# A change to a kernel

A Trainium2 kernel in Tile. Each change is traced through the code before it is run; then its result is given, and at the end why.

## The inputs

From the reference program:

~~~python
D_MODEL = 1024
BATCH = 1
SEQ = 1024
DEPTH = 2
N_META = 16
HEAD_DIM = 64
A_Q_HEADS = D_MODEL // HEAD_DIM
A_KV_HEADS = A_Q_HEADS // 4
IDX_HEADS = 8
IDX_DIM = 64
B_HEADS = D_MODEL // HEAD_DIM
D_FF = 4 * D_MODEL
BLOCK = 128
TOPK_MAX = 256
ROPE_THETA = 10000.0
EPS = 1e-6
N_A = DEPTH // 2
N_B = DEPTH - N_A
A_Q_W = A_Q_HEADS * HEAD_DIM
A_KV_W = A_KV_HEADS * HEAD_DIM
IDX_Q_W = IDX_HEADS * IDX_DIM
A_SPLITS = (A_Q_W, A_Q_W + A_KV_W, A_Q_W + 2 * A_KV_W,
            A_Q_W + 2 * A_KV_W + IDX_Q_W, A_Q_W + 2 * A_KV_W + IDX_Q_W + IDX_DIM)
A_IN_W = A_SPLITS[-1] + IDX_HEADS
B_W = B_HEADS * HEAD_DIM
KV_IN_W = 2 * B_W + B_HEADS
kernel_name = "yoco_dsa_fox_hybrid"
_drawn_inputs = setup_inputs
def setup_inputs(seed: int = 0) -> dict:
    key = jax.random.key(seed)
    ks = jax.random.split(key, 18)
    def dense(k, shape, fan_in, scale=1.0):
        return jax.random.normal(k, shape, jnp.float32) * (scale * fan_in ** -0.5)
    def gain(k, shape):
        return 1.0 + 0.02 * jax.random.normal(k, shape, jnp.float32)
    kv_kv = dense(ks[11], (D_MODEL, 2 * B_W), D_MODEL)
    kv_f = dense(ks[17], (D_MODEL, B_HEADS), D_MODEL, 0.25)
    return {
        "x": jax.random.normal(ks[0], (BATCH, SEQ, D_MODEL), jnp.float32),
        "meta_tokens": jax.random.normal(ks[1], (N_META, D_MODEL), jnp.float32),
        "attn_norm": gain(ks[2], (DEPTH, D_MODEL)),
        "mlp_norm": gain(ks[3], (DEPTH, D_MODEL)),
        "mlp_w1": dense(ks[4], (DEPTH, D_MODEL, D_FF), D_MODEL),
        "mlp_w2": dense(ks[5], (DEPTH, D_FF, D_MODEL), D_FF),
        "a_w_in": dense(ks[6], (N_A, D_MODEL, A_IN_W), D_MODEL),
        "a_q_gain": gain(ks[7], (N_A, HEAD_DIM)),
        "a_k_gain": gain(ks[8], (N_A, HEAD_DIM)),
        "a_w_out": dense(ks[9], (N_A, A_Q_W, D_MODEL), A_Q_W),
        "kv_norm": gain(ks[10], (D_MODEL,)),
        "kv_w": jnp.concatenate([kv_kv, kv_f], axis=1),
        "kv_f_bias": jax.random.uniform(ks[12], (B_HEADS,), jnp.float32, 1.0, 4.0),
        "kv_k_gain": gain(ks[13], (HEAD_DIM,)),
        "b_w_q": dense(ks[14], (N_B, D_MODEL, B_W), D_MODEL),
        "b_q_gain": gain(ks[15], (N_B, HEAD_DIM)),
        "b_w_out": dense(ks[16], (N_B, B_W, D_MODEL), B_W),
    }
def setup_inputs(seed=0):
    import zlib
    import numpy as np
    out = dict(_drawn_inputs(seed))
    spreads = {}
    factors = {'attn_norm': 3.578,
     'a_q_gain': 8.0,
     'a_k_gain': 8.0,
     'kv_norm': 8.0,
     'kv_k_gain': 8.0,
     'b_q_gain': 8.0}
    for name, (base, spread) in spreads.items():
        noise = np.random.default_rng([zlib.crc32(name.encode()), seed]).standard_normal(out[name].shape)
        drawn = base * np.exp(spread * noise) if base else spread * noise
        out[name] = __import__('jax').numpy.asarray(drawn.astype(out[name].dtype))
    for name, factor in factors.items():
        out[name] = (out[name] * factor).astype(out[name].dtype)
    return out
~~~

## The kernel

This version passes the check below. Parts that the changes do not touch are left out, as marked.

~~~python
import math
from contextlib import ExitStack
from itertools import islice
import concourse.bass as bass
import concourse.tile as tile
from concourse import mybir
from concourse.masks import make_identity
from concourse._compat import with_exitstack
F32 = mybir.dt.float32
F32R = mybir.dt.float32r
I32 = mybir.dt.int32
AF = mybir.ActivationFunctionType
OP = mybir.AluOpType
PSUM = bass.MemoryType.PSUM
P = 128
D = 1024
NK = D // P
SEQ = 1024
NMETA = 16
T = SEQ + NMETA
NB = SEQ // P
NW = NB + 1
HD = 64
AH = 16
# ... lines 25 to 28 left out
EPS = 1e-6
# ... lines 30 to 33 left out
CH_A = ((0, 348), (348, 346), (694, 346))
CH_Q = ((NMETA, 342), (NMETA + 342, 342), (NMETA + 684, 340))
CH_B = ((NMETA, 512), (NMETA + 512, 512))
CH_V = ((0, NMETA + 256), (NMETA + 256, 256), (NMETA + 512, 256), (NMETA + 768, 256))
SQW = 348
HMAX = T // 2
# ... lines 40 to 42 left out
ROPE_POOL = tuple(f"q{i}" for i in range(8)) + ("k0", "k1")
# ... lines 44 to 47 left out
L = [NMETA + P * (b + 1) for b in range(NB)]
# ... lines 49 to 55 left out
WIN = [(0, NMETA)] + [(NMETA + P * b, P) for b in range(NB)]
VWIN = [(P * b, P) for b in range(NB)] + [(SEQ, NMETA)]
# ... lines 58 to 83 left out
def trunk(ctx: ExitStack, tc: tile.TileContext, x, meta_tokens, attn_norm, mlp_norm, mlp_w1, mlp_w2,
          a_w_in, a_q_gain, a_k_gain, a_w_out, kv_norm, kv_w, kv_f_bias, kv_k_gain,
# ... lines 86 to 89 left out
    cst = ctx.enter_context(tc.tile_pool(name="cst", bufs=1))
    psum = {}
    def open_banks(name, sizes=None):
        psum.pop("wide", None)
        psum["n"] = sizes or {"ps": 4, "pt": 3, "po": 1, "pw": 2}
        psum["p"] = tc.alloc_tile_pool(name=name, bufs=1, space=PSUM, reuse_waits="tile")
    open_banks("psa", {"ps": 2, "pw": 3})
    wp = ctx.enter_context(tc.tile_pool(name="wp", bufs=2))
    big = ctx.enter_context(tc.tile_pool(name="big", bufs=1))
    n_ps = [0]
    def wide():
        n_ps[0] += 1
        return psum["p"].tile([P, 1024], F32, tag="pw", name=f"ps{n_ps[0]}", bufs=psum["n"].get("pw", 2))
    def bank(tag="ps"):
        if tag == "ps" and "wide" in psum:
            if not psum["wide"]:
                t = wide()
                psum["wide"] += [t[:, 512:], t[:, 0:512]]
            return psum["wide"].pop()
        n_ps[0] += 1
        tag = tag if tag in psum["n"] else "ps"
        return psum["p"].tile([P, 512], F32, tag=tag, name=f"ps{n_ps[0]}", bufs=psum["n"][tag])
    nc.scalar.preload_act_table_set("natural_log_exp_and_others")
    ident = cst.tile([P, P], F32, name="ident")
    make_identity(nc, ident)
# ... lines 115 to 123 left out
    nc.vector.memset(ones, -0.5 / D)
    eps = cst.tile([P, 1], F32, name="eps")
    nc.vector.memset(eps, EPS)
    gains = cst.tile([P, 6], F32, name="gains")
    G_AQ, G_AK, G_BK, G_BQ = (gains[:, i:i + 1] for i in range(4))
    ng = cst.tile([P, 4, NK], F32, name="ng")
    def copy(dst, src, scale=1.0):
        nc.scalar.activation(dst, src, AF.Copy, scale=scale)
    def f32(ap):
        return ap.bitcast(F32)
    def split(hi, lo, src, pool=False):
        copy(hi, src)
        (nc.gpsimd if pool else nc.vector).tensor_tensor(lo, src, f32(hi), OP.subtract)
    n_w = [0]
    def w_tiles():
        n_w[0] += 1
        i = n_w[0]
        return (wp.tile([P, NK, P], F32, tag="wr", name=f"wr{i}"), wp.tile([P, NK, P], F32R, tag="wh", name=f"wh{i}"),
                wp.tile([P, NK, P], F32R, tag="wl", name=f"wl{i}"))
    def weights(w, c0, n, r0=0, gain=None, pool=False):
        raw, wh, wl = w_tiles()
        nc.sync.dma_start(raw[:, :, 0:n], w[r0:r0 + D, c0:c0 + n].rearrange("(k p) m -> p k m", p=P))
        if gain is not None:
            nc.gpsimd.tensor_tensor(raw[:, :, 0:n], raw[:, :, 0:n],
                                    gain.rearrange("p (k o) -> p k o", o=1).to_broadcast([P, NK, n]), OP.mult)
        split(wh[:, :, 0:n], wl[:, :, 0:n], raw[:, :, 0:n], pool)
        return wh, wl
    def wide_weights(w, c0, gain=None):
        out_ = []
        for half in range(2):
            raw, wh, wl = (t.rearrange("p k m -> p (k m)").rearrange("p (k m) -> p k m", k=NK // 2) for t in w_tiles())
            nc.sync.dma_start(raw, w[half * 512:half * 512 + 512, c0:c0 + 256].rearrange("(k p) m -> p k m", p=P))
            if gain is not None:
                g = gain[:, 4 * half:4 * half + 4]
                nc.gpsimd.tensor_tensor(raw, raw, g.rearrange("p (k o) -> p k o", o=1).to_broadcast([P, NK // 2, 256]),
                                        OP.mult)
            split(wh, wl, raw)
            out_.append((wh, wl))
        return out_
    def gemm(w, c0, n, xh, xl, chunks, evac, r0=0, gain=None, pool=False):
        wh, wl = weights(w, c0, n, r0, gain, pool)
        outs = [bank("pt" if n_w[0] % 2 else "ps") for _ in chunks]
        for k in range(NK):
            for j, (a, b) in enumerate(((wh, xh), (wh, xl), (wl, xh))):
                for o, (s, m) in zip(outs, chunks):
                    nc.tensor.matmul(o[0:n, 0:m], a[:, k, 0:n], b[:, k, s:s + m],
                                     start=(k == 0 and j == 0), stop=(k == NK - 1 and j == 2))
            if k == NK - 1:
                evac([(o, s, m) for o, (s, m) in zip(outs, chunks)])
            yield
    def gemm_c(w, c0, n, xh, xl, chunks, evac, gain=None, pool=False, fine=False):
        wh, wl = weights(w, c0, n, 0, gain, pool)
        post = None
        for s, m in chunks:
            o = bank()
            for k in range(NK):
                for j, (a, b) in enumerate(((wh, xh), (wh, xl), (wl, xh))):
                    nc.tensor.matmul(o[0:n, 0:m], a[:, k, 0:n], b[:, k, s:s + m],
                                     start=(k == 0 and j == 0), stop=(k == NK - 1 and j == 2))
                if fine and k in (2, 5):
                    if post is not None:
# ... lines 185 to 187 left out
            if post is not None:
                post()
            post = evac(o, s, m)
            yield
        if post is not None:
            post()
    def gemm_v(w, c0, xh, xl, evac, gain=None):
        ws = wide_weights(w, c0, gain)
        for t, (t0, n) in enumerate(VWIN):
            o = bank()
            for half, (wh, wl) in enumerate(ws):
                for k in range(NK // 2):
                    for j, (a, b) in enumerate(((xh, wh), (xl, wh), (xh, wl))):
                        nc.tensor.matmul(o[0:n, 0:256], a[:, 4 * half + k, t0:t0 + n], b[:, k, :],
                                         start=(half == 0 and k == 0 and j == 0),
                                         stop=(half == 1 and k == NK // 2 - 1 and j == 2))
            evac(t, n, o)
            yield
    def weave(*gs):
        live = [[g[0], g[1], 0, g[2] if len(g) > 2 else 1.0] for g in gs]
# ... lines 208 to 212 left out
    def run(g):
        for _ in g:
            pass
    def pump(g, n):
        for _ in range(n):
            if next(g, "end") == "end":
                return False
        return True
    def chain(*gs):
        for g in gs:
            yield from g
    def newton(y, v, y2):
        nc.vector.scalar_tensor_tensor(y2, v, -0.5 * EPS, y2, OP.add, OP.mult)
        nc.vector.scalar_tensor_tensor(y, y2, 1.5, y, OP.add, OP.mult)
    def rsqrt_small(v, y, y2):
        nc.scalar.activation(y2, v, AF.Ln)
        nc.scalar.activation(y, y2, AF.Exp, scale=-0.5)
        nc.vector.tensor_tensor(y2, y, y, OP.mult)
        nc.vector.tensor_tensor(y2, y2, v, OP.mult)
        nc.vector.tensor_scalar(y2, y2, -0.5, 1.5, OP.mult, OP.add)
        nc.vector.tensor_tensor(y, y, y2, OP.mult)
    n_hn = [0]
    HWID = SQW
    def head_norm(hp, o, s, m, gain, dst, sqt, nb, ee=None):
        n_hn[0] += 1
        i = n_hn[0]
        src = o[:, 0:m]
        sq = sqt[:, 0:m]
        nc.scalar.activation(sq, src, AF.Square)
        return lambda: head_norm_rest(hp, i, src, sq, s, m, gain, dst, nb, ee)
    def head_norm_rest(hp, i, src, sq, s, m, gain, dst, nb, ee):
        ss = bank("pt" if ee is None else "ps")
        nc.tensor.matmul(ss[:, 0:m], sel, sq, start=True, stop=True)
        v = ss[:, 0:m]
        ln = hp.tile([P, HWID], F32, tag="ln", name=f"ln{i}", bufs=1)[:, 0:m]
        y = hp.tile([P, HWID], F32, tag="y", name=f"y{i}", bufs=1)[:, 0:m]
        if ee is None:
            nc.scalar.activation(ln, v, AF.Ln, bias=eps, scale=-2.0)
        else:
            vs = sq
            nc.vector.tensor_tensor(vs, v, ee[:, s:s + m], OP.add)
            nc.scalar.activation(ln, vs, AF.Ln, scale=-2.0)
        nc.scalar.activation(y, ln, AF.Exp, scale=-0.5)
        if ee is None:
            nc.scalar.activation(ln, y, AF.Square)
            nc.vector.scalar_tensor_tensor(ln, v, -0.5 * EPS, ln, OP.add, OP.mult)
        else:
            nc.gpsimd.tensor_tensor(ln, y, y, OP.mult)
            nc.vector.tensor_tensor(ln, vs, ln, OP.mult)
        nc.vector.scalar_tensor_tensor(y, ln, 1.5, y, OP.add, OP.mult)
        nc.vector.scalar_tensor_tensor(dst, src, gain, y, OP.mult, OP.mult)
    FULL = [P, NK, T]
    s3 = big.tile([P, IH, T], F32R, tag="A", name="qis")
    scb = big.tile(FULL, F32, tag="B", name="sc")
    sc = scb.rearrange("p k t -> p (k t)")
    spare = sc[:, SC_W:]
    eqb, rank = spare[:, 0:T], spare[:, T:2 * T]
    wi = spare[0:IH, T:2 * T]
    ajunk = spare[:, 2 * T:2 * T + L[6] // 2].bitcast(mybir.dt.bfloat16)
    sqa = spare[:, 2 * T + L[6] // 2:3 * T + L[6] // 2]
    bias0 = sqa
    def scs(b):
        return sc[:, SC_OFF[b]:SC_OFF[b] + L[b]]
    att_in = tc.alloc_tile_pool(name="att_in", bufs=1, reuse_waits="tile")
    tri = att_in.tile([P, P], F32, name="tri")
    nc.vector.memset(tri, 0.0)
    nc.gpsimd.affine_select(out=tri, in_=tri, pattern=[[-1, P]], compare_op=OP.is_ge, fill=NEG,
                            base=0, channel_multiplier=1)
    xst = att_in.tile([P, NW, AG, P], F32, tag="va", name="xst")
    ka = att_in.tile([P, AG // 2, T], F32, name="ka")
    s8 = att_in.tile([P, 3, NW * AH], F32, name="s8")
    xp = tc.alloc_tile_pool(name="xp", bufs=1, reuse_waits="tile")
    xh = xp.tile(FULL, F32R, name="xh")
    xl = xp.tile(FULL, F32R, name="xl")
# ... lines 287 to 289 left out
    gB, xsq = ka[:, 0, 0:D], ka[:, 1, 0:D]
    x_st = att_in.tile([P, NW, 4], F32, name="x_st")
    def prenorm():
        for t, (t0, n) in enumerate(WIN):
            xt = vaf[:, t % 4 * D:t % 4 * D + D]
            nc.sync.dma_start(xt[0:n], x_rows(t))
            if t == 0:
                nc.sync.dma_start(gB, attn_norm[0:1, :].to_broadcast([P, D]))
            ss, v, y, y2 = (x_st[0:n, t, i:i + 1] for i in range(4))
            nc.scalar.activation(xsq[0:n], xt[0:n], AF.Square, accum_out=ss)
            nc.scalar.activation(v, ss, AF.Ln, bias=eps[0:n], scale=1.0 / D)
            nc.scalar.activation(y, v, AF.Exp, scale=-0.5)
            nc.vector.tensor_scalar(v, ss, -0.5 / D, None, OP.mult)
# ... lines 303 to 305 left out
            pt = wide().rearrange("p (k q) -> p k q", k=NK)
            for k in range(NK):
                nc.tensor.transpose(pt[:, k, 0:n], xt[0:n, k * P:(k + 1) * P], ident[0:n, 0:n])
            split(xh[:, :, t0:t0 + n], xl[:, :, t0:t0 + n], pt[:, :, 0:n])
            yield
    w_in = a_w_in[0]
    with tc.tile_pool(name="inw", bufs=2, reuse_waits="tile") as iw:
        rc = iw.tile([P, T], F32, name="rc", bufs=1)
        rs = iw.tile([P, T], F32, name="rs", bufs=1)
        def rope(src, dst, rows, name, s, m):
            rot = iw.tile([P, HWID], F32, tag="rot", name=f"rot{name}_{s}", bufs=3)[0:rows, 0:m]
            src, c, sn = src[0:rows, 0:m], rc[0:rows, s:s + m], rs[0:rows, s:s + m]
            for q in range(0, rows, 32):
                o = q ^ 32
                nc.sync.dma_start(rot[q:q + 32], src[o:o + 32])
            nc.gpsimd.tensor_tensor(rot, rot, sn, OP.mult)
            nc.gpsimd.tensor_tensor(src, src, c, OP.mult)
            (nc.gpsimd if name in ROPE_POOL else nc.vector).tensor_tensor(dst, src, rot, OP.add)
        trifar = iw.tile([P, P], F32, name="trifar", bufs=1)
# ... lines 325 to 327 left out
        kih = iw.tile([P, T], F32R, name="kih", bufs=1)
        kil = iw.tile([P, T], F32R, name="kil", bufs=1)
        wsg = iw.tile([P, NB, IH], F32, name="wsg", bufs=1)
        wab = iw.tile([P, NB, IH], F32, name="wab", bufs=1)
        def raw_tile(name, s):
            return iw.tile([P, HWID], F32, tag="raw", name=f"raw_{name}_{s}", bufs=5)
        def ends(s):
            return s == CH_A[-1][0]
        def ki_evac(o, s, m):
            raw = raw_tile("ki", s)
            cs = slice(s, s + m)
            copy(raw[0:HD, 0:m], o[0:HD, 0:m])
            copy(wi[:, cs], o[HD:HD + IH, 0:m])
            rope(raw, raw[0:HD, 0:m], HD, "ki", s, m)
            split(kih[0:HD, cs], kil[0:HD, cs], raw[0:HD, 0:m])
# ... lines 343 to 346 left out
            def post():
                wt = bank("pt")
                for b in bs:
                    t0 = NMETA + P * b
                    nc.tensor.transpose(wt[:, b * IH:b * IH + IH], wi[:, t0:t0 + P], ident[0:IH, 0:IH])
                wv = wt[:, b0 * IH:b1 * IH].rearrange("p (b h) -> p b h", h=IH)
                sg, ab = wsg[:, b0:b1], wab[:, b0:b1]
                nc.vector.tensor_scalar(sg, wv, 0.0, 2.0, OP.is_ge, OP.mult)
                nc.vector.tensor_scalar(sg, sg, -1.0, None, OP.add)
                nc.vector.scalar_tensor_tensor(ab, wv, IH ** -0.5 * HD ** -0.5, sg, OP.mult, OP.mult)
            return post
        def qi_evac(mi):
            def evac(o, s, m):
                raw = raw_tile(f"qi{mi}", s)
                copy(raw[:, 0:m], o[:, 0:m])
                rope(raw, raw[:, 0:m], P, f"qi{mi}", s, m)
                e, o = s3[:, 2 * mi, s:s + m], s3[:, 2 * mi + 1, s:s + m]
                r0, r1 = raw[0:HD, 0:m], raw[HD:P, 0:m]
                copy(e[0:HD], r0)
                copy(o[HD:P], r1)
                nc.vector.tensor_tensor(e[HD:P], r0, f32(e[0:HD]), OP.subtract)
                nc.vector.tensor_tensor(o[0:HD], r1, f32(o[HD:P]), OP.subtract)
            return evac
        def k_evac(mi):
            def evac(o, s, m):
                raw = raw_tile(f"k{mi}", s)
                rest = head_norm(iw, o, s, m, G_AK, raw[:, 0:m], sqa[:, s:], 1)
                def post():
                    rest()
                    rope(raw, ka[:, mi, s:s + m], P, f"k{mi}", s, m)
                return post
            return evac
        def v_evac(t, n, o):
            split(va[0:n, t, :, 0:HD], va[0:n, t, :, HD:P], o[0:n, 0:KW].rearrange("p (g d) -> p g d", d=HD))
        rqb, qas = [], []
        def q_evac(mi):
            def evac(o, s, m):
                raw = raw_tile(f"q{mi}", s)
                nc.scalar.activation(sqa[:, s:s + m], o[:, 0:m], AF.Square)
                copy(raw[:, 0:m], o[:, 0:m], G_AQ)
                if mi == 0 and s == 0:
                    qas.append(big.tile(FULL, F32, tag="A", name="qa"))
                rope(raw, qas[0][:, mi, s:s + m], P, f"q{mi}", s, m)
                if not ends(s):
                    return None
                def post():
                    for t, (t0, n) in enumerate(WIN):
                        nc.tensor.matmul(rqb[0][:, t * AH + 2 * mi:t * AH + 2 * mi + 2], sqa[:, t0:t0 + P], sel2,
                                         start=True, stop=True)
                return post
            return evac
        def scores(b):
            sb = scs(b)
            t0 = NMETA + P * b
            for h in range(IH):
                for cs in pairs_of(L[b]):
# ... lines 403 to 405 left out
                    for i, (s1, _) in enumerate(cs):
                        nc.tensor.matmul(o[:, i, 0:m], s3[:, h, t0:t0 + P], kih[:, s1:s1 + m], start=True, stop=False)
                        nc.tensor.matmul(o[:, i, 0:m], s3[:, h, t0:t0 + P], kil[:, s1:s1 + m], start=False, stop=True)
                    tm = o[:, 0:c, 0:m]
                    nc.scalar.activation(tm, tm, AF.Relu, scale=wab[:, b, h:h + 1])
                    dst = sb[:, s:s + c * m].rearrange("p (c q) -> p c q", c=c)
                    if h == 0:
                        nc.vector.tensor_scalar(dst, tm, wsg[:, b, h:h + 1], None, OP.mult)
                    else:
                        nc.vector.scalar_tensor_tensor(dst, tm, wsg[:, b, h:h + 1], dst, OP.mult, OP.add)
# ... lines 416 to 423 left out
        def count(b, dst, th, op):
            nc.vector.tensor_scalar(eqb[:, 0:L[b]], scs(b), th, None, op, OP.add, accum_out=dst[:, b:b + 1])
# ... lines 426 to 433 left out
        def threshold(b0, b1):
            bs = slice(b0, b1)
# ... lines 436 to 447 left out
            for bit in range(30, -1, -1):
                nxt = (1 << (bit - 1)) if bit else 0
                cf = cand[:, cur].bitcast(F32)
                for b in on_act:
                    nc.scalar.activation(ajunk[:, 0:L[b]], scs(b), AF.Sign, bias=cf[:, b:b + 1], scale=-1.0,
# ... lines 453 to 487 left out
        def a_gemm(c0, n, evac, chunks=CH_A, fine=False, pool=True):
            return gemm_c(w_in, c0, n, xh, xl, chunks, evac, pool=pool, fine=fine)
        QI = QW + 2 * KW
        def index(c):
            yield from a_gemm(QI + 512, HD + IH, ki_evac, CH_A[c:c + 1])
            for mi in range(IH // 2):
                yield from a_gemm(QI + mi * P, P, qi_evac(mi), CH_A[c:c + 1], pool=False)
        pre = prenorm()
        pump(pre, 4)
# ... lines 497 to 500 left out
        weave((index(2), 5), (chain(*[scores(b) for b in range(2, 5)]), 12))
        for i, g in enumerate((a_q_gain[0], a_k_gain[0], kv_k_gain, b_q_gain[0])):
            for half in range(2):
                nc.sync.dma_start(gains[HD * half:HD * half + HD, i:i + 1], g.rearrange("(p o) -> p o", o=1))
        va = att_in.tile([P, NW, AG, P], F32R, tag="va", name="va")
        nc.gpsimd.memset(f32(va[:, NB]), 0.0)
        weave((chain(*[scores(b) for b in range(5, NB)]), 12),
              (gemm_v(w_in, QW + KW, xh, xl, v_evac), 9))
        psum["p"].release()
        open_banks("psb")
        rqb.append(bank("po"))
        thr = threshold(2, NB)
        weave((islice(thr, 34), 34),
              (chain(*[a_gemm(QW + mi * P, P, k_evac(mi), fine=True) for mi in range(2)],
# ... lines 515 to 517 left out
        nc.vector.tensor_scalar(rv, rqb[0][:, 0:NW * AH], EPS, None, OP.add)
        rsqrt_small(rv, ry, ry2)
# ... lines 520 to 522 left out
        nc.vector.memset(bias0[:, 0:NMETA], 0.0)
        nc.vector.tensor_copy(bias0[:, NMETA:L[0]], tri)
# ... lines 525 to 528 left out
    for i, g in enumerate((mlp_norm[0], mlp_norm[1], kv_norm, attn_norm[1])):
        nc.sync.dma_start(ng[:, i, :], g.rearrange("(k p) -> p k", p=P), allow_slow_non_contiguous=True)
    with tc.tile_pool(name="atw", bufs=2, reuse_waits="tile") as aw:
        ks1 = aw.tile([P, AG, 2, T - KA], F32R, name="ks1", bufs=1)
        pbuf = [aw.tile([P, T], F32, name=f"pb{i}", bufs=1) for i in range(8)]
        pm = aw.tile([NMETA, AH * NMETA + P], F32, name="pm", bufs=1)
# ... lines 535 to 537 left out
        thm = aw.tile([NMETA, 2, AH * NMETA], F32R, name="thm", bufs=1)
        qsm = aw.tile([P, AH, NMETA], F32R, name="qsm", bufs=1)
        qs_ = [aw.tile([P, AH, P], F32R, name=f"qs{i}", bufs=1) for i in range(2)]
        ks0 = aw.tile([P, AG, 2, KA], F32R, name="ks0", bufs=1)
        def k_stack(ks, s, e):
            for g in range(AG):
                p0_, p1_ = HD * (g % 2), HD * (g % 2) + HD
                o0, o1 = HD - p0_, P - p0_
                d = slice(s % KA, s % KA + e - s)
                split(ks[p0_:p1_, g, 0, d], ks[p0_:p1_, g, 1, d], ka[p0_:p1_, g // 2, s:e])
                nc.sync.dma_start(f32(ks[o0:o1, g, :, d]), f32(ks[p0_:p1_, g, :, d]))
        def q_stack(t0, qs):
            qb = qa[:, :, t0:t0 + qs.shape[-1]]
            copy(qs[0:HD, 0::2], qb[0:HD])
            copy(qs[HD:P, 1::2], qb[HD:P])
            eng = nc.vector if t0 < L[1] else nc.gpsimd
            eng.tensor_tensor(qs[HD:P, 0::2], qb[0:HD], f32(qs[0:HD, 0::2]), OP.subtract)
            eng.tensor_tensor(qs[0:HD, 1::2], qb[HD:P], f32(qs[HD:P, 1::2]), OP.subtract)
            return qs
        k_stack(ks0, 0, L[1])
        def pv_out(po, g, t0, n, name):
            pov = po[:, 0:4 * n].rearrange("p (i e q) -> p i e q", i=2, e=2)
            for c0, e in ((0, 0), (HD, 1)):
                dst = qa[c0:c0 + HD, 2 * g:2 * g + 2, t0:t0 + n]
                copy(dst, pov[HD - c0:P - c0, :, e])
                nc.vector.tensor_tensor(dst, dst, pov[c0:c0 + HD, :, e], OP.add)
        def meta_block():
            qs = q_stack(0, qsm)
            o = bank()
            M = NMETA
            for h in range(AH):
# ... lines 569 to 587 left out
            pt = bank()
# ... lines 589 to 605 left out
        def unit(b, g, qs, pr):
            n = L[b]
            bias = bias0 if b == 0 else scs(b)
# ... lines 609 to 628 left out
            for j in range(4):
# ... lines 630 to 638 left out
                if j % 2:
                    pair = slice(j - 1, j + 1)
                    for i in (j - 1, j):
                        nc.scalar.activation(pr[i][:, 0:n], pr[i][:, 0:n], AF.Exp, bias=nm[:, 1, i:i + 1],
                                             scale=-1.0, accum_out=nm[:, 2, i:i + 1])
# ... lines 644 to 652 left out
        def pv_stream(units):
            steps = [(b, g, pr, kb) for b, g, pr in units for kb in range(b + 2)]
            ths = {}
            def front(i):
                b, g, pr, kb = steps[i]
                c0 = P * kb
                rest = kb == b + 1
                rows, q0 = (NMETA, Q0) if rest else (P, 0)
                n = P - q0
                pt = bank("pt")
# ... lines 663 to 682 left out
            for i, (b, g, pr, kb) in enumerate(steps):
# ... lines 684 to 689 left out
                dst = po.rearrange("p (j q) -> p j q", j=4)[:, :, P - n:]
                src = th[0:rows, :, 0:4 * n].rearrange("p v (j q) -> p v j q", j=4)
# ... lines 692 to 722 left out
    ep = tc.alloc_tile_pool(name="ep", bufs=1, reuse_waits="tile")
    def mean_square(acc, chunks):
        for s, m in chunks:
            ss = bank()
            nc.tensor.matmul(ss[:, 0:m], ones, acc[:, s:s + m], start=True, stop=True)
            nc.vector.tensor_scalar(acc[:, s:s + m], ss[:, 0:m], -2.0, EPS, OP.mult, OP.add)
# ... lines 729 to 733 left out
    def normed(h, s0, H, half, gain, y, st, ops):
        a = s0 + half * H
        for j in range(4):
            for i in range(2):
                k = j + 4 * i
                dst = st[i][:, j, 0:H]
                nc.vector.scalar_tensor_tensor(dst, h[:, k, a:a + H], gain[:, k:k + 1], y[:, a:a + H], OP.mult, OP.mult)
                hi, lo = ops[i]
                split(hi[:, j], lo[:, j], dst)
            yield
    def project_out(att, w, h, s0, H, gain, resid, y, st, ops, name):
        pcs = pieces(H)
        with tc.tile_pool(name=f"op{name}", bufs=1, reuse_waits="tile") as op:
# ... lines 747 to 752 left out
            sq = ep.tile([P, 2, HMAX], F32, tag="sq", name=f"osq{name}")
            def out_evac(half, mi):
                a = s0 + half * H
                def evac(outs):
# ... lines 757 to 773 left out
            def rnorm(half):
                a = s0 + half * H
                q, t = sq[:, (NK - 1) % 2, 0:H], sq[:, NK % 2, 0:H]
                for s, m in pcs:
                    ss = bank("pt")[:, 0:m]
                    ln, yy, tt = q[:, s:s + m], y[:, a + s:a + s + m], t[:, s:s + m]
# ... lines 780 to 789 left out
            def part(half, mi):
                ah, al, _ = hl[half]
# ... lines 792 to 812 left out
    def x_transposed(spare):
        for t, (t0, n) in enumerate(WIN):
            xt = spare[:, t % 2 * D:t % 2 * D + D]
            nc.sync.dma_start(xt[0:n], x_rows(t))
            for c in range(2):
                pt = bank().rearrange("p (j q) -> p j q", j=4)
# ... lines 819 to 823 left out
    def mlp(att, w_out, h, layer, s0, H, tag, gain, resid, after):
# ... lines 825 to 828 left out
        with tc.tile_pool(name=f"st{layer}", bufs=1, reuse_waits="tile") as sp:
# ... lines 830 to 837 left out
            with tc.tile_pool(name=f"mlp{layer}", bufs=1, reuse_waits="tile") as mp, \
                    tc.tile_pool(name=f"psm{layer}", bufs=1, space=PSUM, reuse_waits="tile") as pm_:
# ... lines 840 to 854 left out
                def prepare(*os):
                    for o in os:
                        for j in range(4):
                            x1, x2, u = (st[i][:, j, 0:H] for i in range(3))
                            if o == S1:
                                nc.vector.tensor_tensor(u, u, y[:, b:b + H], OP.mult)
                                src = u
                            elif o == S2:
                                nc.vector.tensor_tensor(x1, u, x1, OP.subtract)
                                src = x1
                            elif o == S4:
                                nc.vector.tensor_tensor(x2, x2, x1, OP.subtract)
                                src = x2
                            elif o == S3:
# ... lines 869 to 871 left out
                                src = x1
                            else:
                                src = u
                            split(ops[o][0][:, j], ops[o][1][:, j], src)
                q11 = ep.tile([P, 2, HMAX], F32, tag="sq", name=f"q11_{layer}")
# ... lines 877 to 882 left out
                    g = wp.tile([P, 2, 4, P], F32R, tag=("wh", "wl")[i % 2], name=f"g{layer}_{i}", bufs=2)
# ... lines 884 to 886 left out
                def w_raw(n):
                    if n >= NPAIR:
                        n -= NPAIR
                        blk, m = n // 4, n % 4
                        src = w2[blk * D:blk * D + D, m * 256:m * 256 + 256].rearrange("(j t p) m -> t p j m", t=2, p=P)
                        n += NPAIR
                    else:
                        src = w1[:, n * 256:n * 256 + 256].rearrange("(t j p) m -> t p j m", t=2, p=P)
# ... lines 895 to 903 left out
                def product(t, g, x_, start, stop):
                    (wh, wl), (xh, xl) = g, x_
                    for j in range(4):
                        for v, (a, c) in enumerate(((wh, xh), (wh, xl), (wl, xh))):
                            for i, (o, m) in enumerate(pcs):
# ... lines 909 to 913 left out
                def out(n, o, src):
                    nc.sync.dma_start(rdr[n // 4, o, :, n % 4, :], src)
# ... lines 916 to 918 left out
                def add(dst, t):
                    nc.vector.tensor_tensor(dst, dst, pv(t), OP.add)
# ... lines 921 to 935 left out
                def refresh(n, o):
# ... lines 937 to 939 left out
                    nb = 3 if blk == 0 else 6
                    for hh in range(2):
                        k = 2 * ORDER.index(o) + hh
                        split(ops[o][0][:, 2 * hh:2 * hh + 2], ops[o][1][:, 2 * hh:2 * hh + 2], loads.pop((blk, k)))
                        if k + nb < 14:
                            fetch(blk, k + nb)
                def pair(n):
# ... lines 947 to 950 left out
                    def sums(k):
                        if k == 2:
                            t[1] = w_sum(n, b12, b11)
                        elif k == 3:
                            t[2] = w_sum(n, b22, t[1])
                        elif k == 5:
                            t[3] = w_sum(n, b22, b12)
                        elif k == 6:
# ... lines 959 to 971 left out
                    def p1():
                        product(a, op(0), ops[A11], True, False)
                        if up:
                            copy(sv(u1), pv(a))
# ... lines 976 to 993 left out
                    def p6():
                        c = t["c"]
                        product(a, op(3), ops[S2], False, False)
                        if up:
                            copy(sv(q(1)), pv(c))
                            copy(sv(q(0)), pv(a))
# ... lines 1000 to 1024 left out
                    def p4():
                        product(a, op(6), ops[A22], False, True)
                        if up:
# ... lines 1028 to 1033 left out
                            nc.scalar.activation(c21, c21, AF.Square)
                            nc.vector.tensor_tensor(s1, c21, u3, OP.add)
                            out(n, S1, s1)
                            nc.vector.tensor_tensor(s2, s1, u1, OP.subtract)
                            nc.vector.tensor_tensor(c21, u1, c21, OP.subtract)
                            out(n, S3, c21)
                            out(n, S2, s2)
                            nc.gpsimd.tensor_tensor(u2, u2, s2, OP.subtract)
# ... lines 1042 to 1052 left out
                t2 = op_tile(ep, "xl", f"opb{layer}", 2)
# ... lines 1054 to 1079 left out
        open_banks(f"ps{layer}")
# ... lines 1081 to 1083 left out
    def to_b(mp, accum, mi):
        if mi == 0:
            xb["acc"] = ep.tile([P, T], F32, tag="acc", name="acc1")
            nc.scalar.activation(xb["acc"], ht[:, mi], AF.Square)
        else:
            sq = ep.tile([P, T], F32, tag="sq", name=f"fsq{mi}")
            nc.scalar.activation(sq, ht[:, mi], AF.Square)
            nc.gpsimd.tensor_tensor(xb["acc"], xb["acc"], sq, OP.add)
        nc.sync.dma_start(hsp[:, mi, NMETA:], ht[:, mi, NMETA:])
    mlp(qa, a_w_out[0], ht, 0, 0, T // 2, "A", ng[:, 0], x_transposed, to_b)
    vb_ = xb["acc"]
    xb["h"] = big.tile(FULL, F32R, tag="A", name="xhb")
    xb["l"] = ep.tile(FULL, F32R, tag="xl", name="xlb")
    for k in range(NK):
        split(xb["h"][:, k], xb["l"][:, k], ht[:, k])
    xh, xl = xb["h"], xb["l"]
    cdr = tc.dram_tile([AH, T], F32, name="cdr")
    G_KV, G_ATT = ng[:, 2], ng[:, 3]
    with tc.tile_pool(name="bw", bufs=2, reuse_waits="tile") as bw:
        F0, F1 = 96, 112
        rt = bw.tile([P, 3, NW], F32, name="rt", bufs=1)
        rtok = rt[:, 1]
        cq = bw.tile([P, NB, AH], F32, name="cq", bufs=1)
        sqb = ep.tile([P, T], F32, tag="sq", name="sqb")
        z = bw.tile([P, T], F32, tag="kr", name="z")
        c8 = bw.tile([P, T], F32, tag="kr", name="c8")
        fb = bw.tile([P, 1], F32, name="fb", bufs=1)
        zz, cc, vv, yy = z[F0:F1], c8[F0:F1], vb_[F0:F1], sqb[F0:F1]
        def f_evac(outs):
            for o, s, m in outs:
                nc.vector.tensor_tensor(zz[:, s:s + m], o[F0:F1, 0:m], yy[:, s:s + m], OP.mult)
            nc.vector.tensor_scalar(zz, zz, fb[F0:F1], None, OP.add)
            nc.vector.scalar_tensor_tensor(cc, zz, -1.0, zz, OP.mult, OP.min)
            nc.scalar.activation(cc, cc, AF.Exp)
            nc.scalar.activation(cc, cc, AF.Ln, bias=1.0)
            nc.vector.scalar_tensor_tensor(zz, zz, 0.0, cc, OP.min, OP.subtract)
            nc.vector.tensor_tensor_scan(cc, zz, zz, 0.0, OP.add, OP.min)
            nc.vector.tensor_scalar(cc, cc, -8.0, None, OP.mult)
            nc.sync.dma_start(cdr, cc)
        def c_columns():
            ct = bank()
            for b in range(NB):
                t0 = NMETA + P * b
                nc.tensor.transpose(ct[:, b * AH:b * AH + AH], cc[:, t0:t0 + P], ident[F0:F1, F0:F1])
# ... lines 1128 to 1145 stand in the diff
            return sqb[:, i * SQW:i * SQW + SQW]
        def bk_evac(mi):
            def evac(o, s, m):
                if s == 0:
                    kr[mi] = bw.tile([P, T], F32, tag="kr", name=f"kr{mi}")
                return head_norm(bw, o, s, m, G_BK, kr[mi][:, s:s + m], sq_tile(), 2, vb_)
            return evac
        vst = {}
        def bv_evac(t):
            def evac(o, s, m):
                if s == 0:
                    vst[t] = bw.tile([P, NW, 2, P], F32R, tag="bvs", name=f"bvs{t}")
                    nc.gpsimd.memset(f32(vst[t][:, 0]), 0.0)
                raw = sqb[:, 2 * SQW:2 * SQW + m]
                copy(raw, o[:, 0:m])
                return lambda: v_rest(t, raw, s, m)
            return evac
        def v_rest(t, raw, s, m):
            pt = bank().rearrange("p (j q) -> p j q", j=4)
            ws = [(w, t0, n) for w, (t0, n) in enumerate(WIN) if s <= t0 < s + m]
            for j, (w, t0, n) in enumerate(ws):
                nc.tensor.transpose(pt[0:n, j, :], raw[:, t0 - s:t0 - s + n], ident)
            for j, (w, t0, n) in enumerate(ws):
                src = pt[0:n, j].rearrange("p (i d) -> p i d", i=2)
                hi, lo = vst[t][0:n, w, :, 0:HD], vst[t][0:n, w, :, HD:P]
                copy(hi, src, rtok[0:n, w:w + 1])
                nc.vector.scalar_tensor_tensor(lo, src, rtok[0:n, w:w + 1], f32(hi), OP.mult, OP.subtract)
        qb_ = big.tile(FULL, F32, tag="B", name="qb")
        def bq_evac(mi):
            def evac(o, s, m):
                return head_norm(bw, o, s, m, G_BQ, qb_[:, mi, s:s + m], sq_tile(), 2, vb_)
            return evac
        def q_gemm(t):
            return gemm_c(b_w_q[0], t * P, P, xh, xl, CH_Q, bq_evac(t), gain=G_ATT, fine=True)
        def k_gemm(t):
            return gemm_c(kv_w, t * P, P, xh, xl, CH_A, bk_evac(t), gain=G_KV, fine=True)
        def v_gemm(t):
# ... lines 1183 to 1189 stand in the diff
            t = h // 2
            a0, a1 = HD * (h % 2), HD * (h % 2) + HD
            o0, o1 = HD - a0, P - a0
            ks = bw.tile([P, 2, K0], F32R, tag="bk0", name=f"bk0{h}")
            split(ks[a0:a1, 0], ks[a0:a1, 1], kr[t][a0:a1, 0:K0])
            nc.sync.dma_start(f32(ks[o0:o1]), f32(ks[a0:a1]))
            cb = bw.tile([P, T], F32, tag="bcb", name=f"bcb{h}", bufs=1)
            nc.sync.dma_start(cb, cdr[h:h + 1, :].to_broadcast([P, T]))
            return ks, cb, stage_q(h, 0)
        def stage_1(h):
            t = h // 2
            a0, a1 = HD * (h % 2), HD * (h % 2) + HD
            o0, o1 = HD - a0, P - a0
            ks = bw.tile([P, 2, 512], F32R, tag="bk1", name=f"bk1{h}", bufs=1)
            split(ks[a0:a1, 0], ks[a0:a1, 1], kr[t][a0:a1, K0:])
            nc.sync.dma_start(f32(ks[o0:o1]), f32(ks[a0:a1]))
            return ks, stage_q(h, 1)
        def stage_q(h, half):
            a0, a1 = HD * (h % 2), HD * (h % 2) + HD
            o0, o1 = HD - a0, P - a0
            qs = bw.tile([P, 512], F32R, tag=f"bq{half}", name=f"bq{h}_{half}", bufs=1)
            q = qb_[a0:a1, h // 2, NMETA + 512 * half:NMETA + 512 * half + 512]
            copy(qs[a0:a1], q)
            nc.vector.tensor_tensor(qs[o0:o1], q, f32(qs[a0:a1]), OP.subtract)
            return qs
        def fox_unit(h, half, st, pr):
            mx = bw.tile([P, 4, 4], F32, tag="bmx", name=f"bmx{h}_{half}")
            nm = bw.tile([P, 4, 4], F32, tag="bnm", name=f"bnm{h}_{half}", bufs=3)
# ... lines 1218 to 1220 left out
            for j in JORD:
                b = 4 * half + j
                n = L[b]
                pr[j] = pj = bw.tile([P, n], F32, tag=f"bp{b}", name=f"bp{b}_{h}", bufs=BPB[b])
# ... lines 1225 to 1228 left out
                for ci, (s, m) in enumerate(cs):
                    o = bank()
# ... lines 1231 to 1235 left out
                    dst = nm[:, 0, j:j + 1] if ci == len(cs) - 1 else mx[:, j, ci:ci + 1]
                    nc.vector.tensor_tensor_reduce(pj[:, s:s + m], o[:, 0:m], pj[:, s:s + m], -(HD ** -0.5),
                                                   -FAR if ci == 0 else mx[:, j, ci - 1:ci], OP.add, OP.min, dst)
                    yield
                if j in (JORD[1], JORD[3]):
                    j = j - j % 2 + 1
                    pair = slice(j - 1, j + 1)
                    for i in (j - 1, j):
                        nc.scalar.activation(pr[i], pr[i], AF.Exp, bias=nm[:, 0, i:i + 1], scale=-1.0,
# ... lines 1245 to 1249 left out
        def whole_b(h, i):
            w = WHOLE_B if h >= AH - 2 else 0
            return i * w % 8 + w >= 8
        def fox_stream(units):
            steps = [(h, half, pr, kb) for h, half, pr in units for kb in range(4 * half + 5)]
            ths = {}
            def front(i):
                h, half, pr, kb = steps[i]
                rows = P
                c0 = 0 if kb == 0 else NMETA + P * (kb - 1)
                j0 = max(0, kb - 1 - 4 * half)
                pt = bank("pt")
                for j in range(j0, 4):
                    nc.tensor.transpose(pt[:, j * P:j * P + P], pr[j][:, c0:c0 + P], ident)
                full = whole_b(h, i)
                th = bw.tile([P, 2, 512], F32 if full else F32R, tag="bth", name=f"bth{h}_{half}_{kb}", bufs=LOOKB + 1)
                if full:
                    copy(th[0:rows, 0, j0 * P:], pt[0:rows, j0 * P:])
                else:
                    split(th[0:rows, 0, j0 * P:], th[0:rows, 1, j0 * P:], pt[0:rows, j0 * P:])
                ths[i] = th, rows, j0
            for i in range(LOOKB):
                front(i)
            for i, (h, half, pr, kb) in enumerate(steps):
                if i + LOOKB < len(steps):
                    front(i + LOOKB)
                if kb == 0:
                    po = bank("po")
                th, rows, j0 = ths.pop(i)
                last = 4 * half + 4
                v_kb = vst[h // 2][0:rows, kb, h % 2, :]
                if whole_b(h, i):
                    nc.tensor.matmul(po[:, j0 * P:], f32(v_kb), th[0:rows, 0, j0 * P:], start=kb == 0, stop=kb == last)
                else:
                    for v in range(2):
                        nc.tensor.matmul(po[:, j0 * P:], v_kb, th[0:rows, v, j0 * P:],
                                         start=(kb == 0 and v == 0), stop=(kb == last and v == 1))
                if kb == last:
                    a0, a1 = HD * (h % 2), HD * (h % 2) + HD
                    c0 = NMETA + 512 * half
                    dst = qb_[a0:a1, h // 2, c0:c0 + 512]
                    copy(dst, po[HD - a0:P - a0])
                    nc.vector.tensor_tensor(dst, dst, po[a0:a1], OP.add)
                yield
        units = [(h, half, []) for h in range(AH) for half in range(2)]
# ... lines 1295 to 1298 left out
        for u, (h, half, pr) in enumerate(units):
# ... lines 1300 to 1302 left out
            elif h + 1 < AH:
                st[h + 1] = [stage_0(h + 1)]
            if half == 0 and h % 2 == 0:
                if u:
                    run(fill)
# ... lines 1308 to 1317 left out
        run(pvs)
    h2 = big.tile(FULL, F32, tag="A", name="h2")
    for mi in range(NK):
        nc.sync.dma_start(h2[:, mi, NMETA:], hsp[:, mi, NMETA:])
    def to_out(mp, accum, mi):
        ot = mp.tile([P, NB, P], F32, tag="raw2", name=f"ot{mi}", bufs=3)
        pt = accum()
        for j in range(NB):
            t0 = NMETA + P * j
            nc.tensor.transpose(pt[:, j // 4, (j % 4) * P:(j % 4) * P + P], h2[:, mi, t0:t0 + P], ident)
        for half in range(2):
            copy(ot[:, 4 * half:4 * half + 4], pt[:, half].rearrange("p (j q) -> p j q", j=4))
        nc.sync.dma_start(out[:, mi * P:mi * P + P].rearrange("(b p) d -> p b d", p=P), ot)
    mlp(qb_, b_w_out[0], h2, 1, NMETA, SEQ // 2, "B", ng[:, 1], None, to_out)
    ep.release()
    psum["p"].release()
_INS = ["x", "meta_tokens", "attn_norm", "mlp_norm", "mlp_w1", "mlp_w2", "a_w_in", "a_q_gain", "a_k_gain",
        "a_w_out", "kv_norm", "kv_w", "kv_f_bias", "kv_k_gain", "b_w_q", "b_q_gain", "b_w_out"]
# ... lines 1336 to 1364 left out
~~~

## The check

Each version is built for the chip and then run in the instruction-level simulator with its race detector on. The run must end, and the outputs must be finite and agree with the reference within bounds. A version can fail by a data race, a semaphore race, a deadlock, NaN or inf, wrong values, a read of memory that it has not written, or a refusal by the build. The simulator fills memory that was never written with NaN and refuses most reads of bytes that still belong to an earlier tile. Tile gives a tile its slot at its first write; tiles of one tag take their slots in the order in which the code first writes them, while other ready work may be reordered; a deadlock over slots is found when the kernel is built.

## Change 1, to the kernel above

~~~diff
--- before.py
+++ after.py
@@ -1128,18 +1128,6 @@
             copy(cq, ct[:, 0:NB * AH].rearrange("p (b h) -> p b h", h=AH), -1.0)
         forget = gemm(kv_w, 2 * D + AH - F1, F1, xh, xl, CH_A, f_evac, gain=G_KV)
         pump(forget, NK - 1)
-        nc.sync.dma_start(fb[F0:F1], kv_f_bias.rearrange("(p o) -> p o", o=1))
-        mean_square(vb_, CH_A)
-        for c in range(3):
-            pt = bank().rearrange("p (j q) -> p j q", j=4)
-            for j in range(3):
-                t0, n = WIN[3 * c + j]
-                nc.tensor.transpose(pt[:, j, :], vb_[:, t0:t0 + P], ident)
-            nc.vector.tensor_copy(rt[:, 0, 3 * c:3 * c + 3], pt[:, 0:3, 0])
-        rsqrt_small(rt[:, 0], rt[:, 1], rt[:, 2])
-        rsqrt_small(vv, yy, zz)
-        nc.vector.tensor_scalar(vb_, vb_, -0.5 * EPS, None, OP.mult)
-        run(forget)
         kr = {}
         def sq_tile():
             i = n_hn[0] % 2
@@ -1183,7 +1171,22 @@
             return gemm_c(kv_w, D + t * P, P, xh, xl, CH_V, bv_evac(t), gain=G_KV, fine=True)
         def qkv(t):
             return chain(q_gemm(t), k_gemm(t), v_gemm(t))
-        run(chain(q_gemm(0), k_gemm(0)))
+        q0, k0 = q_gemm(0), k_gemm(0)
+        pump(q0, 3)
+        pump(k0, 3)
+        nc.sync.dma_start(fb[F0:F1], kv_f_bias.rearrange("(p o) -> p o", o=1))
+        mean_square(vb_, CH_A)
+        for c in range(3):
+            pt = bank().rearrange("p (j q) -> p j q", j=4)
+            for j in range(3):
+                t0, n = WIN[3 * c + j]
+                nc.tensor.transpose(pt[:, j, :], vb_[:, t0:t0 + P], ident)
+            nc.vector.tensor_copy(rt[:, 0, 3 * c:3 * c + 3], pt[:, 0:3, 0])
+        rsqrt_small(rt[:, 0], rt[:, 1], rt[:, 2])
+        rsqrt_small(vv, yy, zz)
+        nc.vector.tensor_scalar(vb_, vb_, -0.5 * EPS, None, OP.mult)
+        run(forget)
+        run(chain(q0, k0))
         c_columns()
         run(v_gemm(0))
         def stage_0(h):
~~~

### Trace

1. Hunk by hunk.
- Hunk 1 removes, after `pump(forget, NK - 1)`, the `fb` DMA, `mean_square(vb_, CH_A)`, three groups of transposes into `rt`, two `rsqrt_small` calls, the scaling of `vb_` and `run(forget)`.
- Hunk 2 creates `q0` and `k0`, pumps each three times, puts the removed block after that, then runs `chain(q0, k0)`. Touched: PSUM tag `ps` (4 slots), perhaps `pt` (3), `sqb`, `vb_`, `zz`, `kr[0]`, `qb_`, and weight tags with 2 slots.

2. What do three pumps do? `gemm_c` yields once per chunk, and `CH_Q` and `CH_A` have three chunks each. Pump 1 does chunk 0 and calls `evac`, whose return value becomes `post`. During chunk 1 that post is called (the fine branch at `k in (2,5)` is partly left out, but `post()` before the next evac bounds it). Pump 3 ends with the posts of chunks 0 and 1 issued and that of chunk 2 pending.

3. What does a post read? `head_norm_rest` with `ee=vb_` does `tensor_tensor(vs, v, ee[:, s:s + m], OP.add)`. In the old order `vb_` held -0.5·EPS times the mean square plus EPS. Now it still holds the raw accumulator from `to_b`, a positive sum of eight squares per partition. The bytes are written, so this is no uninitialised read.

4. How large is that? `v` is about -0.5 of a head's mean square. With hidden variance s, `attn_norm` scaled by 3.578 gives a mean square near 12.8s, while the accumulator is near 8s. `Ln` takes `scale=-2.0`: 12.8s - 16s is negative for many elements. A logarithm of a negative number would give NaN in `qb_`, if execution gets there.

5. Does `sqb` survive? `sq_tile` alternates two slices by `n_hn[0] % 2`. The pending chunk 2 of q shares parity with chunk 1 of k, so its squares are overwritten before its post. `rsqrt_small(vv, yy, zz)` then writes rows 96 to 111 across `sqb`. This is ordered by Tile, but the values are wrong.

6. Do weights fit? `forget` still needs its `wh`/`wl` for k = 7, and q takes the second slot. `k0`'s weights then need a third tile of `wh` with `wp` at `bufs=2`. Its slot must come from `forget`, whose last matmuls at k = 7 are now issued after `pump(k0, 3)`, or from q. Q's matmuls are all done after three pumps; only posts remain, and they read no weights. Q's slot frees, so this closes if slots come from a free pool, as tiles take one at first write.

7. PSUM slots. `open_banks` gives `ps` 4, `pt` 3, `po` 1. `forget` holds three banks from its first step until `f_evac`. Their tag is `"pt" if n_w[0] % 2 else "ps"`. Which parity?

8. Counting `w_tiles`: `index(c)` makes 1 + 4 = 5, for three chunks 15. `gemm_v` makes 2 through `wide_weights`. The k gemms make 2 and the q gemms 8. Total 27. The projection works over eight `mi` (and two halves), so it adds 8 or 16, an even number; its call is left out, as are two of the index calls. `forget` is then an even-numbered call, so its three banks are `ps`, leaving one.

9. With one `ps` slot free the old block ran: each `mean_square` bank is released before the next, as are the transpose banks, and `run(forget)` came before any `head_norm`. Now q chunk 0 takes the fourth slot. `head_norm` keeps `src = o[:, 0:m]` until the final multiply in `head_norm_rest`. Chunk 1's `o = bank()` is first written at k = 0, before the chunk 0 post, so it needs a fifth slot.

10. Can any of the four be freed? Chunk 0's slot needs the post, whose `ss = bank("ps")` comes after chunk 1's bank in tag order. The three `forget` banks need `f_evac`, which reads `yy`, which needs `mean_square`, whose `bank()` comes later still in the same tag. Reordering cannot help, because first writes of one tag keep code order. Every holder waits on a later allocation: a cycle.

11. If the parity were odd instead, `ps` would have four free: pending q chunk 2, two k banks and `ss` make exactly four, and it would run on to step 4's NaN.

12. Weighing: the slot cycle is met at build time, ahead of any value; its one soft point is the left-out part of the count. Behind it stand the early `vb_` reads, giving NaN, and the overwritten `sqb`. The forecast is a deadlock over PSUM slots.

Verdict before the run: it deadlocks (chance of passing: 2 in 100).

### Result

The version deadlocked.

~~~text
DeadlockException: Deadlock detected!
Tile h2_22493 (needed by I-22494, InstDMACopy from kernel.py::1324) is waiting for a slot of tag 'A' of pool 'big' (bufs=1); all of that tag's slots are held by xhb_14790.
Tile bvs2_16841 (needed by I-16842, InstMemset from kernel.py::1146) is waiting for a slot of tag 'bvs' of pool 'bw' (bufs=2); all of that tag's slots are held by bvs0_15229, bvs1_15896.
Tile wh47_15198 (needed by I-15202, InstActivation from kernel.py::131) is waiting for a slot of tag 'wh' of pool 'wp' (bufs=2); all of that tag's slots are held by wh45_14893, wh46_14926.
Tile ps506_14932 (needed by I-14933, InstMatmult from kernel.py::181) is waiting for a slot of tag 'ps' of pool 'ps0' (bufs=4); all of that tag's slots are held by ps502_14825, ps503_14826, ps504_14827, ps505_14899.
Tile wr49_15590 (needed by I-15593, InstDMACopy from kernel.py::145) is waiting for a slot of tag 'wr' of pool 'wp' (bufs=2); all of that tag's slots are held by wr47_15197, wr48_15357.
If the tiles on a line above must be live at the same time, raise bufs= for their tag or give some of them another tag.
  line 1364, in kernel: with _tile.TileContext(nc) as tc:
~~~

## Why change 1 failed

Another version passed the same check. Against the failing version (the hunks that bear on the fault; 5 others are left out):

~~~diff
--- before.py
+++ after.py
@@ -160,9 +160,9 @@
             split(wh, wl, raw)
             out_.append((wh, wl))
         return out_
-    def gemm(w, c0, n, xh, xl, chunks, evac, r0=0, gain=None, pool=False):
+    def gemm(w, c0, n, xh, xl, chunks, evac, r0=0, gain=None, pool=False, tag=None):
         wh, wl = weights(w, c0, n, r0, gain, pool)
-        outs = [bank("pt" if n_w[0] % 2 else "ps") for _ in chunks]
+        outs = [bank(tag or ("pt" if n_w[0] % 2 else "ps")) for _ in chunks]
         for k in range(NK):
             for j, (a, b) in enumerate(((wh, xh), (wh, xl), (wl, xh))):
                 for o, (s, m) in zip(outs, chunks):
@@ -1101,14 +1098,12 @@
     G_KV, G_ATT = ng[:, 2], ng[:, 3]
     with tc.tile_pool(name="bw", bufs=2, reuse_waits="tile") as bw:
         F0, F1 = 96, 112
-        rt = bw.tile([P, 3, NW], F32, name="rt", bufs=1)
-        rtok = rt[:, 1]
         cq = bw.tile([P, NB, AH], F32, name="cq", bufs=1)
         sqb = ep.tile([P, T], F32, tag="sq", name="sqb")
         z = bw.tile([P, T], F32, tag="kr", name="z")
         c8 = bw.tile([P, T], F32, tag="kr", name="c8")
         fb = bw.tile([P, 1], F32, name="fb", bufs=1)
-        zz, cc, vv, yy = z[F0:F1], c8[F0:F1], vb_[F0:F1], sqb[F0:F1]
+        zz, cc, yy = z[F0:F1], c8[F0:F1], vb_[F0:F1]
         def f_evac(outs):
             for o, s, m in outs:
                 nc.vector.tensor_tensor(zz[:, s:s + m], o[F0:F1, 0:m], yy[:, s:s + m], OP.mult)
@@ -1126,7 +1121,7 @@
                 t0 = NMETA + P * b
                 nc.tensor.transpose(ct[:, b * AH:b * AH + AH], cc[:, t0:t0 + P], ident[F0:F1, F0:F1])
             copy(cq, ct[:, 0:NB * AH].rearrange("p (b h) -> p b h", h=AH), -1.0)
-        forget = gemm(kv_w, 2 * D + AH - F1, F1, xh, xl, CH_A, f_evac, gain=G_KV)
+        forget = gemm(kv_w, 2 * D + AH - F1, F1, xh, xl, CH_A, f_evac, gain=G_KV, tag="pt")
         pump(forget, NK - 1)
         kr = {}
         def sq_tile():
@@ -1172,19 +1167,16 @@
         def qkv(t):
             return chain(q_gemm(t), k_gemm(t), v_gemm(t))
         q0, k0 = q_gemm(0), k_gemm(0)
-        pump(q0, 3)
-        pump(k0, 3)
+        pump(q0, 2)
+        pump(k0, 2)
         nc.sync.dma_start(fb[F0:F1], kv_f_bias.rearrange("(p o) -> p o", o=1))
         mean_square(vb_, CH_A)
-        for c in range(3):
-            pt = bank().rearrange("p (j q) -> p j q", j=4)
-            for j in range(3):
-                t0, n = WIN[3 * c + j]
-                nc.tensor.transpose(pt[:, j, :], vb_[:, t0:t0 + P], ident)
-            nc.vector.tensor_copy(rt[:, 0, 3 * c:3 * c + 3], pt[:, 0:3, 0])
-        rsqrt_small(rt[:, 0], rt[:, 1], rt[:, 2])
-        rsqrt_small(vv, yy, zz)
-        nc.vector.tensor_scalar(vb_, vb_, -0.5 * EPS, None, OP.mult)
+        nc.scalar.activation(c8, vb_, AF.Ln)
+        nc.scalar.activation(z, c8, AF.Exp, scale=-0.5)
+        nc.vector.tensor_tensor(c8, z, z, OP.mult)
+        nc.vector.tensor_tensor(c8, c8, vb_, OP.mult)
+        nc.vector.tensor_scalar(c8, c8, -0.5, 1.5, OP.mult, OP.add)
+        nc.vector.tensor_tensor(vb_, z, c8, OP.mult)
         run(forget)
         run(chain(q0, k0))
         c_columns()
~~~

`gemm` takes banks by `bank("pt" if n_w[0] % 2 else "ps")`. The message puts `ps502`, `ps503`, `ps504` in `ps`, and their consecutive ids fit `forget`'s three banks. `ps505`, six ids after `wh45`, is likely q0's chunk 0. Its 24 matmuls and the Square precede `wh46`, and six ids later comes `ps506`, so `ps506` is likely k0's chunk 0. Thus `pump(q0, 3)` covers one chunk, not three.

Four `ps` slots are held. `forget`'s banks are freed by `f_evac`, which reads `yy`, made from `mean_square`, whose `bank()` stands after `ps506` in the same tag. `ps505` waits for `head_norm_rest`, whose `ss` is a later `ps` too. The rule, stated under "The check", is that tiles of one tag are first written in code order; nothing can move. The kernel before the change ran `mean_square` and `run(forget)` before q0 took a bank. The `h2`, `bvs2`, `wh47` and `wr49` lines are likely downstream.

The cure is `tag="pt"`: `forget` fills the three `pt` banks, q0 and k0 take two of `ps`, and two remain for `mean_square`. `pump(q0, 2)` and `pump(k0, 2)` alone would still need five `ps` banks before `mean_square` takes its own (not run).

On a chip. The build stops while the instructions are being ordered, so no program exists and nothing reaches a chip.

The trace in hindsight. Steps 7 to 10 decided it, with the right cycle. Step 8's parity holds: 27 + 16 makes `forget` number 44; its "8 or 16" rested on left-out lines.

False: step 2, "three pumps do ... three chunks": ids show one chunk. Step 3, "Now it still holds the raw accumulator", and steps 4, 11 and 12 on NaN: no post precedes the `vb_` scaling. Step 5, "shares parity with chunk 1 of k": q0 and k0 have one square each, in different slices. Step 6, "Q's matmuls are all done": 24 of 72, and the message shows `wh45` and `wh46` still held, so the slot that freed was `forget`'s. Step 9, "Chunk 1's" fifth bank: likely k0's chunk 0. Step 11, "two k banks": one.

Step 5's `yy` overwrite of pending `sqb` rows is real (not run); the passing version has `yy` in `vb_`.

To carry over. When a generator holding PSUM banks is left pending while other generators are pumped, count the live banks per tag and check that a slot stays free for any later first write in that tag that a holder's release needs. Count pumps against every `yield`, including one that may stand in a left-out fine branch.
